# A change to a kernel

A Trainium2 kernel in Tile. Each change is traced through the code before it is run; then its result is given, and at the end why.

## The inputs

From the reference program:

~~~python
D_MODEL = 1024
BATCH = 1
SEQ = 1024
DEPTH = 1
CHUNK = 64
SGU_BLOCK = 128
SGU_WIDTH = D_MODEL
SGU_GROUPS = 8
SGU_GROUP_DIM = SGU_WIDTH // SGU_GROUPS
RWKV_HEAD = 64
RWKV_WIDTH = D_MODEL
RWKV_HEADS = RWKV_WIDTH // RWKV_HEAD
DECAY_LORA = max(32, int(round(1.8 * D_MODEL ** 0.5 / 32)) * 32)
ICLR_LORA = max(32, int(round(1.8 * D_MODEL ** 0.5 / 32)) * 32)
GATE_LORA = max(32, int(round(0.6 * D_MODEL ** 0.8 / 32)) * 32)
D_FF = int(round(8 * D_MODEL / 3 / 128)) * 128
CONV_WIDTH = 3
LN_EPS = 1e-5
GN_EPS = 64e-5
ALPHA = (2.0 * DEPTH) ** 0.25
BETA = (8.0 * DEPTH) ** -0.25
SHIFT_W = 3 * RWKV_WIDTH + DECAY_LORA + ICLR_LORA + GATE_LORA
IN_COLS = 2 * SGU_WIDTH + SHIFT_W + 2 * D_MODEL
IN_SPLITS = [SGU_WIDTH, 2 * SGU_WIDTH, 2 * SGU_WIDTH + SHIFT_W]
RWKV_SPLITS = [RWKV_WIDTH, 2 * RWKV_WIDTH, 3 * RWKV_WIDTH, 3 * RWKV_WIDTH + DECAY_LORA,
               3 * RWKV_WIDTH + DECAY_LORA + ICLR_LORA]
_first_inputs = setup_inputs
~~~

The reference program's inputs, by name, type and shape:

~~~text
x: float32 [1, 1024, 1024]
ln_in_g: float32 [1024]
ln_in_b: float32 [1024]
w_in: float32 [1, 1024, 7456]
b_gate: float32 [1, 2048]
mu_shift: float32 [1, 3360]
sgu_ln_g: float32 [1, 1024]
sgu_ln_b: float32 [1, 1024]
w_s: float32 [1, 8, 128, 128]
b_s: float32 [1, 8, 128]
w0: float32 [1, 1024]
w2: float32 [1, 64, 1024]
a0: float32 [1, 1024]
a2: float32 [1, 64, 1024]
g2: float32 [1, 160, 1024]
k_k: float32 [1, 1024]
k_a: float32 [1, 1024]
r_k: float32 [1, 16, 64]
lnx_g: float32 [1, 1024]
lnx_b: float32 [1, 1024]
w_o: float32 [1, 1024, 1024]
ln1_g: float32 [1, 1024]
ln1_b: float32 [1, 1024]
w_up: float32 [1, 1024, 5376]
conv_w: float32 [1, 3, 2688]
conv_b: float32 [1, 2688]
w_down: float32 [1, 2688, 1024]
ln2_g: float32 [1, 1024]
ln2_b: float32 [1, 1024]
~~~

## The kernel

This version passes the check below. Parts that the changes do not touch are left out, as marked.

~~~python
from contextlib import ExitStack
import numpy as np
import concourse.bass as bass
from concourse import mybir
from concourse._compat import with_exitstack
from concourse.masks import make_identity
F32 = mybir.dt.float32
F32R = mybir.dt.float32r
AF = mybir.ActivationFunctionType
ALU = mybir.AluOpType
AX = mybir.AxisListType
P = 128
D = 1024
S = 1024
HT = 512
KT = 8
NCH = 8
# ... lines 18 to 24 left out
DECAY_C = float(np.exp(-0.5))
# ... lines 26 to 28 left out
C_LNG, C_LNB, C_L1G, C_L1B = 99, 107, 115, 123
C_SLG, C_SLB = 131, 139
C_CW = 147
C_CB = C_CW + 3 * NF
NPAR = C_CB + NF
# ... lines 34 to 46 stand in the diff
    a_d = [dram.tile([4, NCH, 32, 32], F32, name=f"a_d{i}") for i in range(2)]
# ... lines 48 to 54 stand in the diff
    V.tensor_scalar(nkk, par[:, C_KK:C_KK + 8], -1.0, None, ALU.mult)
    oka = const.tile([P, 8], F32, name="oka")
    V.tensor_scalar(oka, par[:, C_KA:C_KA + 8], -0.5, 1.0, ALU.mult, ALU.add)
    hpar = const.tile([P, 40], F32, name="hpar")
    for i, b in enumerate((C_W0, C_A0, C_KA, C_BGA, C_BGB)):
        V.tensor_scalar(hpar[:, 8 * i:8 * i + 8], par[:, b:b + 8], 0.5, None, ALU.mult)
    half = const.tile([P, 1], F32, name="half")
    G.memset(half, 0.5)
    lnst = const.tile([P, KT, 2], F32, name="lnst")
    eps_ln = const.tile([P, 1], F32, name="eps_ln")
    G.memset(eps_ln, LN_EPS)
    eps_gn = const.tile([P, 1], F32, name="eps_gn")
    G.memset(eps_gn, GN_EPS)
    tri = const.tile([P, P], F32, name="tri")
    G.memset(tri, 0.0)
    G.memset(tri[0:64, 0:64], 1.0)
    G.memset(tri[64:128, 64:128], 1.0)
# ... lines 72 to 74 left out
    V.scalar_tensor_tensor(cm, tri, -1.0 / 64.0, ident, ALU.mult, ALU.add)
    ones = const.tile([P, P], F32, name="ones")
    G.memset(ones, 1.0)
    G.memset(tri, 1.0)
    for q in range(2):
        rs = slice(64 * q, 64 * q + 64)
        for js, op in ((slice(0, 64), ALU.is_gt), (slice(64, 128), ALU.is_ge)):
            G.affine_select(out=tri[rs, js], in_=tri[rs, js], pattern=[[1, 64]], compare_op=op,
                            fill=0.0, base=0, channel_multiplier=-1)
    smask = const.tile([P, P], F32, name="smask")
    G.memset(smask, 1.0)
    G.memset(smask.rearrange("p (c t) -> p c t", t=64)[:, :, 0:1], 0.0)
    def rstd_of(var, eps, scale=1.0, n=1, tag="rs"):
        s = tiny.tile([P, n], F32, name="rs_s", tag=tag + "s")
        A.activation(s, var, AF.Sqrt, bias=eps, scale=scale)
        r = tiny.tile([P, n], F32, name="rs_r", tag=tag + "r")
        V.reciprocal(r, s)
        return r
    def ln_stats(src):
        st = tiny.tile([P, 2, 6], F32, name="ln_st")
        for q in range(2):
            V.bn_stats(st[:, q, :], src[:, q * HT:(q + 1) * HT])
        mv = tiny.tile([P, 2], F32, name="ln_mv")
        V.bn_aggr(mv, st)
        return mv, rstd_of(mv[:, 1:2], eps_ln)
    def normalize(dst, src):
        mv, r = ln_stats(src)
        V.tensor_scalar(dst, src, mv[:, 0:1], r, ALU.subtract, ALU.mult)
    def split(hi, lo, raw, hi_eng="a", lo_eng="g"):
        if hi_eng == "a":
            A.copy(hi, raw)
        elif hi_eng == "g":
            G.tensor_copy(hi, raw)
        else:
            V.tensor_copy(hi, raw)
        (G if lo_eng == "g" else V).tensor_tensor(lo, raw, hi.bitcast(F32), ALU.subtract)
    def mm3(ps, lh, ll, rh, rl, first, last):
        T.matmul(ps, lh, rh, start=first, stop=False)
        T.matmul(ps, lh, rl, start=False, stop=False)
# ... lines 114 to 120 stand in the diff
    xh = [tpool.tile([P, KT, HT], F32R, name=f"xh{h}") for h in range(2)]
    xlo = [tpool.tile([P, KT, HT], F32R, name=f"xlo{h}") for h in range(2)]
    wp = st_w.enter_context(pool("wp", 2))
    sp = st_s.enter_context(pool("sp", 2))
# ... lines 125 to 131 stand in the diff
        return wh, wl
    def gemm(w, h, m=P, xs=None, ps=None, cs=slice(0, HT)):
        if ps is None:
            ps = ps_m.tile([P, HT], F32, name="ps")
        th, tl = (xh, xlo) if xs is None else xs
        for k in range(KT):
            mm3(ps[0:m, cs], w[0][:, k * P:k * P + m], w[1][:, k * P:k * P + m],
                th[h][:, k, cs], tl[h][:, k, cs], k == 0, k == KT - 1)
        return ps
    def shifted(pl, dst, ps, prev, mu, om, m=P):
        sh = pl.tile([P, HT + 1], F32, name="sh")
        if prev is None:
            G.memset(sh[0:m, 0:1], 0.0)
        else:
            G.tensor_copy(sh[0:m, 0:1], prev[0:m, :])
        A.mul(sh[0:m, 1:HT + 1], ps[0:m, :], mu[0:m])
        V.scalar_tensor_tensor(dst, ps[0:m, :], om[0:m], sh[0:m, 0:HT], ALU.mult, ALU.add)
        if prev is not None:
            return None
        cr = tiny.tile([P, 1], F32, name="shc")
        G.tensor_copy(cr[0:m, :], sh[0:m, HT:HT + 1])
        return cr
    lo_p = st_l.enter_context(pool("lora", 1))
    wst_w = lo_p.tile([P, S], F32R, name="wst_w")
    wst_a = lo_p.tile([P, S], F32R, name="wst_a")
    gd0 = lo_p.tile([P, S], F32, name="gd0")
    gd1 = lo_p.tile([96, S], F32R, name="gd1")
    rsel = lo_p.tile([P, 4], F32, name="rsel")
    V.tensor_reduce(rsel, ident.rearrange("p (u q) -> p q u", q=4), AX.X, ALU.add)
    rowm = lo_p.tile([P, 256], F32, name="rowm")
    G.memset(rowm, 0.0)
    for i in range(8):
        G.tensor_copy(rowm[:, 36 * i:36 * i + 4], rsel)
# ... lines 165 to 167 left out
    def lora(i, h, ps):
        hs = slice(h * HT, (h + 1) * HT)
        sl = gd0[:, hs] if i == 1 else sp.tile([P, HT], F32, name="gu")
        prevs[i] = shifted(aw, sl, ps, prevs[i], par[:, C_MUL + i:C_MUL + i + 1], omu[:, 24 + i:25 + i])
# ... lines 172 to 174 left out
        A.activation(sl[LO], sl[LO], AF.Tanh)
# ... lines 176 to 178 left out
    with ExitStack() as st:
        aw = st.enter_context(pool("aw", 1))
        ps_t = st.enter_context(pool("ps_ta", 4, PSUM))
        ps_v = st.enter_context(pool("ps_v", 2, PSUM))
        vh = [aw.tile([P, VW], F32R, name=f"vh{k}") for k in range(KT)]
# ... lines 184 to 190 stand in the diff
            Q = [slice(32 * q, 32 * q + 32) for q in range(3)]
            mc = slice(C_MUL + 2, C_MUL + 3)
            prev = None
            for h in range(2):
                hs = slice(h * HT, (h + 1) * HT)
                pt = ps_t.tile([P, 4, P], F32, name="pt")
                for n in range(4):
                    T.transpose(pt[Q[0], n, :], gdt[:, 4 * h + n, :], ident)
                sl = sp.tile([P, HT], F32, name="gu")[Q[0]]
                prev = shifted(aw, sl, pt.rearrange("p n t -> p (n t)"), prev, par[:, mc], omu[:, 26:27], 32)
# ... lines 201 to 204 left out
        def stage_v(n):
            h, off = n // 4, (n % 4) * P
            tg = aw.tile([P, D], F32, name="xt", bufs=5)
            for j in range(3):
                js = slice(j * VP, (j + 1) * VP)
                pv = ps_v.tile([P, VP], F32, name="pv")
                for k in range(KT):
                    mm3(pv, xh[h][:, k, off:off + P], xlo[h][:, k, off:off + P], vh[k][:, js], vl[k][:, js],
                        k == 0, k == KT - 1)
                w = min(D - j * VP, VP)
                A.activation(tg[:, j * VP:j * VP + w], pv[:, 0:w], AF.Gelu)
# ... lines 216 to 225 stand in the diff
            V.scalar_tensor_tensor(nm, mv[:, 0:1], -1.0, r, ALU.mult, ALU.mult)
            if n == 0:
                V.tensor_scalar(xt, xt, r, nm, ALU.mult, ALU.add)
            else:
                A.activation(xt, xt, AF.Identity, bias=nm, scale=r)
            return xt
        def ln_spread(n, xt):
            h, off = n // 4, (n % 4) * P
            for q in range(2):
                pt = ps_t.tile([P, 4, P], F32, name="pt")
                xf = sp.tile([P, HT], F32, name="fv").rearrange("p (k t) -> p k t", t=P)
                for k in range(4):
                    kk = 4 * q + k
                    T.transpose(pt[:, k, :], xt[:, kk * P:(kk + 1) * P], ident)
                for k in range(4):
                    gk = par[:, C_LNG + 4 * q + k:C_LNG + 4 * q + k + 1]
                    bk_ = par[:, C_LNB + 4 * q + k:C_LNB + 4 * q + k + 1]
                    if q:
                        A.activation(xf[:, k, :], pt[:, k, :], AF.Identity, bias=bk_, scale=gk)
                    else:
                        V.tensor_scalar(xf[:, k, :], pt[:, k, :], gk, bk_, ALU.mult, ALU.add)
                dh = xh[h][:, 4 * q:4 * q + 4, off:off + P]
                V.tensor_copy(dh, xf)
                (G).tensor_tensor(xlo[h][:, 4 * q:4 * q + 4, off:off + P], xf, dh.bitcast(F32), ALU.subtract)
# ... lines 250 to 252 left out
        for n in range(KT + SK):
            if n < KT:
                xts.append(ln_norm(n))
            for ch in (('l', '', '', 'l0', '1234', '56', '', '7') + ("",) * 12)[n]:
                if ch == "l":
                    wl_.append(load_w(T_L + len(wl_), lo_eng="g"))
# ... lines 259 to 264 left out
        for ch in "qvQvvvhvvvv":
# ... lines 266 to 277 left out
    with ExitStack() as st:
        ep = st.enter_context
# ... lines 280 to 286 left out
        def ftile(tag="f", dt=F32):
            return fp.tile([P, HT], dt, name=tag, tag=tag, bufs={"f": 5, "ff": 2}[tag])
# ... lines 289 to 291 left out
        HD = (slice(0, 64), slice(64, 128))
        AR = (slice(0, 4, 3), slice(1, 3))
        QD = [slice(32 * b, 32 * b + 32) for b in range(4)]
        yinv = [b1.tile([P, NCH, 2, 64], F32, name=f"yi{i}") for i in range(2)]
        for t in yinv:
            G.memset(t, 0.0)
        def c8(t):
            return t.rearrange("p (c t) -> p c t", t=64)
        def stage_g(p, nm):
            base, mc = {"k": (T_K, 1), "r": (T_R, 0), "v": (T_VAL, 2)}[nm]
            w = load_w(base + p)
            prev = None
            for h in range(2):
                ps = gemm(w, h)
                dst = b2p.tile([P, HT], F32, name="t_" + nm)
                prev = shifted(b1, dst, ps, prev, par[:, C_MUR + 8 * mc + p:C_MUR + 8 * mc + p + 1],
                               omu[:, 8 * mc + p:8 * mc + p + 1])
# ... lines 309 to 317 stand in the diff
                V.tensor_copy(wah, raw[:, 0:2, :])
                for i in range(2):
                    V.tensor_tensor(wal[HD[i]], raw[HD[i], i, :], wah[HD[i], i, :].bitcast(F32), ALU.subtract)
                V.tensor_copy(g1w, raw[0:96, 2, :])
                V.tensor_tensor(g1w[64:96], raw[64:96, 2, :], g1w[64:96].bitcast(F32), ALU.subtract)
                gen["lw", p] = wah, wal, g0w, g1w
        def head_sum(ps, t):
# ... lines 325 to 327 left out
            T.matmul(ps, bones, th, start=True, stop=False)
            T.matmul(ps, bones, tl, start=False, stop=True)
        def stage_a(p, h):
            pc = lambda base: par[:, base + p:base + p + 1]
            wah, wal = gen["lw", p][0:2]
            hs = slice(h * HT, (h + 1) * HT)
            r, k, v = gen["r", p, h], gen["k", p, h], gen["v", p, h]
            sq = ftile()
            A.activation(sq, k, AF.Square, scale=pc(C_KK))
            pk = ps_p.tile([P, HT], F32, name="pp")
# ... lines 338 to 351 stand in the diff
            psa = ps_p.tile([P, HT], F32, name="pp")
            for i, (ps, st_) in enumerate(((psw, wst_w), (psa, wst_a))):
                T.matmul(ps, wah[:, i, :], st_[:, hs], start=True, stop=False)
                T.matmul(ps, wal[HD[i]], st_[HD[i], hs], start=False, stop=True)
            cs = ftile()
            A.activation(cs, psw, AF.Tanh, bias=hpar[:, p:p + 1], scale=0.5)
            a = ftile()
            A.activation(a, psa, AF.Tanh, bias=hpar[:, 8 + p:9 + p], scale=0.5)
            A.activation(cs, cs, AF.Identity, bias=half, scale=0.5)
            for i in range(4):
                ss = slice(i * P, (i + 1) * P)
                V.tensor_tensor_scan(cs[:, ss], smask, cs[:, ss], 0.0, ALU.mult, ALU.add)
            gam = b2p.tile([P, NCH, 65], F32, name="gam")
            G.memset(gam[:, :, 0:1], 1.0)
            A.activation(gam[:, :, 1:65], c8(cs), AF.Exp, scale=-DECAY_C)
            gin = ftile()
            A.activation(gin, cs, AF.Exp, scale=DECAY_C)
# ... lines 369 to 371 left out
            V.scalar_tensor_tensor(t1, a, 1.0, kkn, ALU.add, ALU.mult)
            V.scalar_tensor_tensor(t1, t1, -0.5, sq, ALU.mult, ALU.mult)
# ... lines 374 to 376 left out
            for hd in range(2):
                rs = HD[hd]
                G.tensor_tensor(ar[rs, :, 3 - hd, :], c8(r)[rs], gam[rs, :, 1:65], ALU.mult)
# ... lines 380 to 382 left out
            nb = b2p.tile([P, NCH, 2, 64], F32, name="nb")
            for hd in range(2):
                rs = HD[hd]
                ot = HD[1 - hd]
                for q in range(2):
                    pg = ps_p.tile([P, 4, 2, 64], F32, name="pp")
                    for c in range(4):
                        T.matmul(pg[:, c, :, :], bk[rs, 4 * q + c, :, :], ar[rs, 4 * q + c, AR[hd], :],
                                 start=True, stop=True)
                    tb = tri.rearrange("p (o a t) -> p o a t", o=1, a=2).to_broadcast([P, 4, 2, 64])
                    cc = slice(4 * q, 4 * q + 4)
                    A.copy(nb[rs, cc, hd, :], pg[rs, :, 0, :])
                    V.tensor_tensor(nb[rs, cc, 1 - hd, :], pg[rs, :, 1, :], tb[rs, :, 1, :], ALU.mult)
# ... lines 396 to 402 stand in the diff
                for c in range(4):
                    T.transpose(pb[:, c, :], bk[:, 4 * q + c, :, :], ident)
                A.copy(bkt[:, 4 * q:4 * q + 4, :], pb)
            sv = b2p.tile([P, NCH, 2, 64], F32, name="sv")
            pv = ps_p.tile([P, 4, P], F32, name="pp")
            for c in range(4):
                T.matmul(pv[:, c, :], v[:, c * P:c * P + P], cm, start=True, stop=True)
            for hd in range(2):
                for q in range(2):
                    A.copy(sv[HD[1 - hd]].rearrange("p (c q) a i -> p c q a i", q=2)[:, :, q, hd, :],
                           pv[HD[q], :, HD[hd]])
            bo = ftile()
            A.mul(bo, r, pc(C_RK))
            G.tensor_tensor(bo, bo, kh, ALU.mult)
# ... lines 417 to 419 left out
            V.tensor_tensor(bv, psb, v, ALU.mult)
            gen["u", p, h] = (ar, bkt, sv, nb, gam, bv)
        def stage_b(p, h):
            nb = gen["u", p, h][3]
# ... lines 424 to 430 stand in the diff
            for s in range(31):
                m, n = s // 4 + 1, 31 - s
                tm = b1.tile([P, 80], F32, name="tm")
                tv = tm[:, 0:m * n].rearrange("u (i j) -> u i j", j=n)
                E.tensor_tensor(tv, yd[:, 0:m, s:s + 1].to_broadcast([P, m, n]),
                                da[:, s:s + 1, s + 1:32].to_broadcast([P, m, n]), ALU.mult)
                E.tensor_tensor(yd[:, 0:m, s + 1:32], yd[:, 0:m, s + 1:32], tv, ALU.add)
            x1 = b1.tile([P, NCH, 32], F32, name="x1")
            V.transpose(x1.rearrange("p c (i q) -> p i c q", q=4), yd)
            y3 = yinv[h]
            for b in range(4):
                V.transpose(y3[QD[b], :, b // 2, 32 * (b % 2):32 * (b % 2) + 32], x1[QD[b]])
            pr = ps_p.tile([P, NCH, 32], F32, name="pp")
            for c in range(NCH):
                for hd in range(2):
                    T.matmul(pr[QD[2 * hd + 1], c, :], nb[QD[2 * hd], c, hd, 32:64], x1[QD[2 * hd], c, :],
                             start=True, stop=True)
            for hd in range(2):
                G.memset(nb[HD[hd], :, hd, :], 0.0)
            rw = b1.tile([P, NCH, 32], F32, name="rw", tag="yd")
            for hd in range(2):
                A.copy(rw[QD[2 * hd + 1]], pr[QD[2 * hd + 1]])
            po = ps_p.tile([P, NCH, 32], F32, name="pp")
            for c in range(NCH):
                for hd in range(2):
                    T.matmul(po[QD[2 * hd], c, :], rw[QD[2 * hd + 1], c, :], y3[QD[2 * hd + 1], c, hd, 32:64],
                             start=True, stop=True)
            for hd in range(2):
                A.copy(y3[QD[2 * hd], :, hd, 32:64], po[QD[2 * hd]])
            gen["y3", p, h] = y3
        carry = {}
        def stage_chain(p, h):
            ar, bkt, sv, nb, gam, bv = gen["u", p, h]
# ... lines 464 to 472 left out
            for c in range(NCH):
                j, cc = divmod(c, 4)
                if cc == 0:
                    py = ps_y.tile([P, 4, 2, 64], F32, name="py")
# ... lines 477 to 493 left out
                if c == NCH - 1:
                    carry[p] = sm.tile([P, 64], F32, name="cr", bufs=1)
                for hd in range(2):
                    rs = HD[hd]
                    nxt = carry[p][rs, :] if c == NCH - 1 else sv[rs, c + 1, hd, :]
                    V.scalar_tensor_tensor(nxt, pst[rs, hd, :], gam[rs, c, 64:65], sgm[rs, :], ALU.mult, ALU.add)
                if cc == 3:
                    pq = py.rearrange("p (m q) a i -> p m q a i", q=2)
                    for hd in range(2):
                        for q in range(2):
                            A.copy(yt[HD[q], 2 * j:2 * j + 2, hd, :], pq[HD[1 - hd], :, q, hd, :])
            yq = ftile("ff")
            A.activation(yq, yn, AF.Square)
            ssq = tiny.tile([P, NCH], F32, name="ssq")
            V.tensor_reduce(ssq, c8(yq), AX.X, ALU.add)
# ... lines 509 to 511 left out
        def stage_fin(p, h):
            yn, (_, _, g0w, g1w), bv = gen["yn", p, h], gen["lw", p], gen["u", p, h][5]
            pc = lambda base: par[:, base + p:base + p + 1]
            hs = slice(h * HT, (h + 1) * HT)
            pt = ps_p.tile([P, HT], F32, name="pp")
            for i in range(4):
                T.transpose(pt[:, i * P:(i + 1) * P], yn[:, i * P:(i + 1) * P], ident)
            yf = ftile("ff")
            A.activation(yf, pt, AF.Identity, bias=pc(C_LB), scale=pc(C_LG))
            V.tensor_tensor(yf, yf, bv, ALU.add)
            psg = ps_p.tile([P, HT], F32, name="pp")
            T.matmul(psg, g0w, gd0[:, hs], start=True, stop=False)
            T.matmul(psg, g1w, gd1[:, hs], start=False, stop=True)
            yb = sp.tile([P, HT], F32, name="yb")
            V.tensor_tensor(yb, yf, psg, ALU.mult)
            gen["yb", p, h] = yb
# ... lines 528 to 536 stand in the diff
                gu = sp.tile([P, HT], F32, name="gu")
                A.activation(gu, pu, AF.Gelu)
                gus.append(gu)
# ... lines 540 to 546 stand in the diff
            gus, vts, wst, bsb = gen["sgu", p]
            wsT = wst
            G.memset(wsT[64:128, 0:64], 0.0)
            pr = ps_p.tile([P, P], F32, name="pp")
            T.matmul(pr, ones, wsT, start=True, stop=True)
            V.scalar_tensor_tensor(bsb, pr, par[:, C_SLB + p:C_SLB + p + 1], bsb, ALU.mult, ALU.add)
            for h in range(2):
                pz = ps_p.tile([P, 4, P], F32, name="pp")
                for n in range(4):
                    T.matmul(pz[:, n, :], vts[h][:, n, :], wsT, start=True, stop=True)
                z = stile()
                V.scalar_tensor_tensor(z.rearrange("p (n c) -> p n c", c=P), pz, par[:, C_SLG + p:C_SLG + p + 1],
                                       bsb.unsqueeze(1).to_broadcast([P, 4, P]), ALU.mult, ALU.add)
                G.tensor_tensor(gus[h], gus[h], z, ALU.mult)
        def stage_ga(p):
            gus = gen["sgu", p][0]
            wg = load_w(T_GA + p)
            for h in range(2):
                pg = gemm(wg, h)
                ga = stile()
                A.activation(ga, pg, AF.Tanh, bias=hpar[:, 24 + p:25 + p], scale=0.5)
                V.scalar_tensor_tensor(gus[h], ga, 1.0, gus[h], ALU.add, ALU.mult)
        def stage_gb(p):
            gus = gen["sgu", p][0]
            wb = load_w(T_GB + p)
            for h in range(2):
                pb = gemm(wb, h)
                gb = stile()
                A.activation(gb, pb, AF.Tanh, bias=hpar[:, 32 + p:33 + p], scale=0.5)
# ... lines 576 to 624 stand in the diff
        ps_o = st.enter_context(pool("ps_o", 3, PSUM))
        ps_t = st.enter_context(pool("ps_to", 3, PSUM))
        woh, wol = [None] * KT, [None] * KT
        for nm in "raw l0 l1 l2 l3 xf h7 h0 h1 h2 h3 h4 l4 l5 l6 h5 l7 h6".split():
            if nm == "raw":
                raws = [wop.tile([P, D], F32, name="wor", bufs=4) for _ in range(4)]
            elif nm == "xf":
                xfs = [wop.tile([P, 4, P], F32, name="xf2", bufs=2) for _ in range(2)]
            else:
                (woh if nm[0] == "h" else wol)[int(nm[1])] = wop.tile([P, D], F32R, name="wo" + nm)
# ... lines 635 to 641 stand in the diff
        load_wo((2, 3))
        if done["W"] == L:
            stage_ga(L)
        load_wo((4, 5))
        gus = stage_gb(L) if done["X"] == L else gen["sgu", L][0]
# ... lines 647 to 653 stand in the diff
        x1h = [xp.tile([P, KT, HT], F32R, name=f"x1h{h}") for h in range(2)]
        x1l = [xp.tile([P, KT, HT], F32R, name=f"x1l{h}") for h in range(2)]
        acc = [xp.tile([P, D], F32, name=f"acc{n}") for n in range(KT)]
        C7 = (KT - 1) * P
# ... lines 658 to 669 stand in the diff
            for j in range(2):
                js = slice(j * HT, (j + 1) * HT)
                po = ps_o.tile([P, HT], F32, name="po")
                for k in range(KT):
                    ks = slice(k * P, (k + 1) * P)
                    mm3(po, mh[:, ks], ml[:, ks], woh[k][:, js], wol[k][:, js], k == 0, k == KT - 1)
                V.scalar_tensor_tensor(acc[n][:, js], po, 0.5, acc[n][:, js], ALU.mult, ALU.add)
            normalize(acc[n], acc[n])
            if n == KT - 1:
                wg0, wv0 = load_w(0, w_up[0]), load_w(0, w_up[NF])
                up0 = [gemm(wg0, 0, xs=(x1h, x1l))]
            for q in range(2):
                pt = ps_t.tile([P, 4, P], F32, name="pt2")
                xf = xfs[q] if n == 0 else wop.tile([P, 4, P], F32, name="xf2", bufs=2)
                for k in range(4):
                    kk = 4 * q + k
                    T.transpose(pt[:, k, :], acc[n][:, kk * P:(kk + 1) * P], ident)
                for k in range(4):
                    kk = 4 * q + k
                    A.activation(xf[:, k, :], pt[:, k, :], AF.Identity, bias=par[:, C_L1B + kk:C_L1B + kk + 1],
                                 scale=par[:, C_L1G + kk:C_L1G + kk + 1])
# ... lines 691 to 693 left out
            if n == KT - 1:
                up0.append(gemm(wv0, 0, xs=(x1h, x1l)))
    st_s.close()
    with ExitStack() as st:
        ep = st.enter_context
        fw = ep(pool("fw", 2))
        fs = ep(pool("fs", 2))
        hp = ep(pool("hp", GRP + 1))
        ps_u = ep(pool("ps_u", 2, PSUM))
# ... lines 703 to 709 stand in the diff
            return wh, wl
        def up(w, h, own=False):
            return gemm(w, h, xs=(x1h, x1l), ps=ps_u.tile([P, HT], F32, name="pu") if own else None)
# ... lines 713 to 719 stand in the diff
            nm = tiny.tile([P, 1], F32, name="ln_nm", tag="rss")
            V.scalar_tensor_tensor(nm, mv[:, 0:1], -1.0, r, ALU.mult, ALU.mult)
            cut = HT if n < KT - 1 else 832
            for j, js in enumerate((slice(0, cut), slice(cut, D))):
                aj = acc[n][:, js]
                if j:
                    A.activation(aj, aj, AF.Identity, bias=nm, scale=r)
                    G.tensor_tensor(aj, aj, bc[0][:, js], ALU.mult)
                    G.tensor_tensor(aj, aj, bc[1][:, js], ALU.add)
# ... lines 729 to 735 stand in the diff
                wg = load2(w_up[f], "fu", 2) if f else wg0
                wv = load_w(0, w_up[NF + f]) if f else wv0
                wd.append(load2(w_dn[f * P:(f + 1) * P, :], "fd", GRP))
                th = hp.tile([P, S], F32R, name="th")
                tl = hp.tile([P, S], F32R, name="tl")
                gb = fs.tile([P, S + 2], F32, name="gb", bufs=1)
                G.memset(gb[:, 0:2], 0.0)
                cw = lambda i: par[:, C_CW + i * NF + f:C_CW + i * NF + f + 1]
                ts = []
                for h in range(2):
                    pg = up(wg, h, True) if f or h else up0[0]
                    A.copy(gb[:, 2 + h * HT:2 + (h + 1) * HT], pg)
                    t0 = fs.tile([P, HT], F32, name="t0", bufs=3)
                    A.activation(t0, pg, AF.Identity, bias=par[:, C_CB + f:C_CB + f + 1], scale=cw(2))
                    V.scalar_tensor_tensor(t0, gb[:, 1 + h * HT:1 + (h + 1) * HT], cw(1), t0, ALU.mult, ALU.add)
                    V.scalar_tensor_tensor(t0, gb[:, h * HT:(h + 1) * HT], cw(0), t0, ALU.mult, ALU.add)
                    A.activation(t0, t0, AF.Gelu)
                    ts.append(t0)
                for h in range(2):
# ... lines 755 to 758 left out
                    G.tensor_tensor(tl[:, hs], ts[h], th[:, hs].bitcast(F32), ALU.subtract)
                hh.append(th)
                hl.append(tl)
            if g == 0:
                bc = load_bc(2)
                for i in range(2):
                    A.mul(bc[i], bc[i], ALPHA)
                for n in range(KT):
                    V.tensor_tensor(acc[n], acc[n], bc[0], ALU.mult)
                    (V if n % 2 else G).tensor_tensor(acc[n], acc[n], bc[1], ALU.add)
            if g == NF // GRP - 1:
                bc = load_bc(4)
            for n in range(KT):
                ns = slice(n * P, (n + 1) * P)
                for j in range(2):
                    js = slice(j * HT, (j + 1) * HT)
# ... lines 775 to 793 left out
def _layout(inp):
    g = {k: np.asarray(v) for k, v in inp.items()}
    w_in = g["w_in"][0]
# ... lines 797 to 801 left out
    pars = [g["w0"], g["a0"], g["k_k"], g["k_a"], g["r_k"], g["lnx_g"], g["lnx_b"], g["b_gate"],
            mu, g["ln_in_g"], g["ln_in_b"], g["ln1_g"], g["ln1_b"],
            g["sgu_ln_g"], g["sgu_ln_b"], cw[0], cw[1], cw[2], g["conv_b"]]
    rows = [g["ln_in_g"], g["ln_in_b"], g["ln1_g"][0], g["ln1_b"][0],
# ... lines 806 to 808 left out
    lor = np.stack([np.tile(w2, (2, 1)), np.tile(a2, (2, 1)), np.tile(g2[P:160], (4, 1)), g2[0:P]])
    return [
        c(g["x"][0]),
        c(np.concatenate([_col_tiles(c(q)) for q in parts], 0)),
        c(np.concatenate([w_in[:, 1024:2048], sh[:, 3328:3360]], 1)),
        c(np.concatenate([_cols(q) for q in pars], 1)),
# ... lines 815 to 822 left out
def kernel(**inputs):
# ... lines 824 to 827 left out
    arrays, args = {}, []
    for i, a in enumerate(_layout(inputs)):
        arrays[f"in_{i}_dram"] = a
        args.append(nc.dram_tensor(f"in_{i}_dram", a.shape, mybir.dt.from_np(a.dtype), kind="ExternalInput").ap())
    args.append(nc.dram_tensor("out_0_dram", (S, D), F32, kind="ExternalOutput").ap())
# ... lines 833 to 836 left out
~~~

## The check

Each version is built for the chip and then run in the instruction-level simulator with its race detector on. The run must end, and the outputs must be finite and agree with the reference within bounds. A version can fail by a data race, a semaphore race, a deadlock, NaN or inf, wrong values, a read of memory that it has not written, or a refusal by the build. The simulator fills memory that was never written with NaN and refuses most reads of bytes that still belong to an earlier tile. Tile gives a tile its slot at its first write; tiles of one tag take their slots in the order in which the code first writes them, while other ready work may be reordered; a deadlock over slots is found when the kernel is built.

## Change 1, to the kernel above

~~~diff
--- before.py
+++ after.py
@@ -34,13 +34,176 @@
 T_U, T_R, T_K, T_VAL, T_L, T_GA, T_GB = 0, 8, 16, 24, 32, 34, 42
 VW = 1056
 VP = VW // 3
+class Recorded:
+    def __init__(self, weave, eng, key):
+        self.w, self.eng, self.key = weave, eng, key
+    def __getattr__(self, op):
+        fn = getattr(self.eng, op)
+        return lambda *a, **k: self.w.add(self.key, op, fn, a, k)
+class Op:
+    __slots__ = ("key", "op", "call", "prio", "cost", "lat", "table", "deps", "users", "left", "ready", "seq", "out", "at")
+class WovenPool:
+    def __init__(self, weave, guard, bufs):
+        self.w, self.guard, self.bufs, self.seen = weave, guard, bufs, {}
+    def __enter__(self):
+        self.real = self.guard.__enter__()
+        return self
+    def __exit__(self, *a):
+        return self.guard.__exit__(*a)
+    def tile(self, shape, dt, name, tag=None, bufs=None):
+        kw = {} if bufs is None else {"bufs": bufs}
+        t = self.real.tile(shape, dt, name=name, **kw, **({} if tag is None else {"tag": tag}))
+        line = self.seen.setdefault(tag or name, [])
+        line.append(t.tensor.name)
+        n = bufs or self.bufs
+        if len(line) > n:
+            self.w.before[t.tensor.name] = line[-1 - n]
+        return t
+class Weave:
+    ENG = {"T": mybir.EngineType.PE, "V": mybir.EngineType.DVE, "A": mybir.EngineType.Activation,
+           "G": mybir.EngineType.Pool, "S": mybir.EngineType.SP}
+    TABLE = {AF.Gelu: "g", AF.Sqrt: "s", AF.Tanh: "e", AF.Exp: "e"}
+    def __init__(self, tc):
+        self.tc, self.on, self.ops, self.before, self.prio = tc, False, [], {}, 0
+    def pool(self, guard, bufs):
+        return WovenPool(self, guard, bufs)
+    def enter(self, ctx, guard, bufs):
+        return ctx.enter_context(self.pool(guard, bufs))
+    def add(self, key, op, fn, a, k):
+        if not self.on:
+            return fn(*a, **k)
+        aps = [q for q in (*a, *k.values()) if isinstance(q, bass.AP)]
+        o = Op()
+        o.key, o.op, o.call, o.prio = key, op, (fn, a, k), self.prio
+        if callable(o.prio):
+            o.prio = o.prio(key)
+        o.out = aps[0]
+        o.table = next((self.TABLE[q] for q in a if isinstance(q, AF) and q in self.TABLE), None) if key == "A" else None
+        o.cost, o.lat = self.cost(key, op, aps, a)
+        o.deps, o.users, o.seq = set(), [], len(self.ops)
+        self.ops.append((o, aps[:1], aps[1:]))
+    @staticmethod
+    def cost(key, op, aps, a):
+        n = int(np.prod(aps[0].shape[1:]))
+        if op == "dma_start":
+            return 60, 2000 + aps[0].size() * 4 / 150
+        if key == "T":
+            if aps[1].dtype == F32R:
+                c = 233 * n / 512
+            elif aps[1].shape[0] == 32:
+                c = 50
+            else:
+                c = (1 if op == "transpose" else 2) * max(85 if n <= 64 else 111, 0.87 * n)
+            return max(c, 30), 200
+        if key == "A":
+            return 150 + 0.95 * n, 100
+        if key == "V":
+            src = int(np.prod(aps[1].shape[1:])) if len(aps) > 1 else n
+            k = max(n, src)
+            if op in ("tensor_copy", "tensor_scalar", "tensor_scalar_max", "memset", "reciprocal"):
+                return 150 + 0.8 * k, 100
+            if op == "transpose":
+                return 435, 100
+            if op == "tensor_tensor_scan":
+                return 190 + 1.7 * k, 100
+            return 190 + (1.05 if k < 512 else 1.3) * k, 100
+        if op == "memset":
+            return 80 + 0.9 * n, 100
+        return (200 + n if op == "tensor_copy" else 270 + 2.15 * n), 100
+    @staticmethod
+    def cells(ap):
+        t = ap.tensor
+        if ap.space == bass.MemoryType.DRAM:
+            return 15, None
+        width = int(np.prod(t.shape[1:]))
+        (step, cnt), rest = ap.ap[0], ap.ap[1:]
+        p0, f0 = divmod(int(ap.offset), width)
+        quads = sum(1 << q for q in range(p0 // 32, (p0 + cnt - 1) // 32 + 1))
+        idx = np.array([f0])
+        for st, c in rest:
+            if st:
+                idx = (idx[:, None] + np.arange(c)[None, :] * st).ravel()
+        m = np.zeros(width, bool)
+        m[idx] = True
+        return quads, m
+    def link(self):
+        seen, every, last = {}, {}, {}
+        for o, outs, ins in self.ops:
+            if o.key == "T" and o.op == "matmul" and not o.call[2]["start"]:
+                ins = ins + outs
+            mine = {}
+            for aps, wr in ((ins, 0), (outs, 1)):
+                for ap in aps:
+                    mine.setdefault(ap.tensor.name, []).append((wr, *self.cells(ap)))
+            for name, acc in mine.items():
+                log = seen.setdefault(name, ([], []))
+                for wr, q, m in acc:
+                    for old in (log[0], log[1]) if wr else (log[1],):
+                        for p, pq, pm in old:
+                            if p is not o and q & pq and (m is None or pm is None or (m & pm).any()):
+                                o.deps.add(p)
+                    log[wr].append((o, q, m))
+                if o.key == "T" and any(ap.tensor.name == name for ap in outs):
+                    if name in last:
+                        o.deps.add(last[name])
+                    last[name] = o
+                every.setdefault(name, []).append(o)
+        for name, ops in every.items():
+            gone = every.get(self.before.get(name), ())
+            for o in ops:
+                o.deps.update(p for p in gone if p.seq < o.seq)
+        for o, _, _ in self.ops:
+            o.deps.discard(o)
+            for p in o.deps:
+                p.users.append(o)
+    def order(self):
+        free = dict.fromkeys("TVAGS", 0.0)
+        table, todo = None, {k: [] for k in "TVAGS"}
+        for o, _, _ in self.ops:
+            o.left, o.ready = len(o.deps), 0.0
+            if not o.left:
+                todo[o.key].append(o)
+        out = []
+        while any(todo.values()):
+            best = None
+            for k, lst in todo.items():
+                if lst:
+                    t = max(free[k], min(o.ready for o in lst))
+                    if best is None or t < best[0]:
+                        best = t, k
+            t, k = best
+            o = min((o for o in todo[k] if o.ready <= t), key=lambda o: (o.prio, o.seq))
+            todo[k].remove(o)
+            c = o.cost
+            if k == "A" and o.table and o.table != table:
+                table, c = o.table, c + 1283
+            o.at = t
+            free[k] = t + c
+            out.append(o)
+            for u in o.users:
+                u.left -= 1
+                u.ready = max(u.ready, t + c + (o.lat if u.key != k or o.op == "dma_start" else 0))
+                if not u.left:
+                    todo[u.key].append(u)
+        assert len(out) == len(self.ops)
+        return out
+    def emit(self):
+        self.on = False
+        self.link()
+        with self.tc.manual_schedule(engines=set(self.ENG.values())):
+            for o in self.order():
+                fn, a, k = o.call
+                fn(*a, **k)
+        self.ops = []
 @with_exitstack
 def hybrid_block(ctx: ExitStack, tc, x, w_in, w_v, pars, rows, bs, ws, lor, w_o, w_up, w_dn, out):
     nc = tc.nc
-    V, A, G, T = nc.vector, nc.scalar, nc.gpsimd, nc.tensor
+    W = Weave(tc)
+    V, A, G, T, SY = (Recorded(W, e, n) for e, n in ((nc.vector, "V"), (nc.scalar, "A"), (nc.gpsimd, "G"),
+                                                    (nc.tensor, "T"), (nc.sync, "S")))
     const = ctx.enter_context(tc.tile_pool(name="const", bufs=1))
     dram = ctx.enter_context(tc.tile_pool(name="dram", bufs=1, space=bass.MemoryType.DRAM))
-    tiny = ctx.enter_context(tc.tile_pool(name="tiny", bufs=4))
+    tiny = W.enter(ctx, tc.tile_pool(name="tiny", bufs=4), 4)
     v_d = dram.tile([KT, P, KT, P], F32, name="v_d")
     m_d = dram.tile([KT, P, S], F32, name="m_d")
     q_d = [dram.tile([2, HT], F32, name=f"q_d{i}") for i in range(4)]
@@ -48,7 +211,7 @@
     ident = const.tile([P, P], F32, name="ident")
     make_identity(nc, ident)
     par = const.tile([P, NPAR], F32, name="par")
-    nc.sync.dma_start(par, pars)
+    SY.dma_start(par, pars)
     omu = const.tile([P, 27], F32, name="omu")
     V.tensor_scalar(omu, par[:, C_MUR:C_MUR + 27], -1.0, 1.0, ALU.mult, ALU.add)
     nkk = const.tile([P, 8], F32, name="nkk")
@@ -114,7 +277,7 @@
         T.matmul(ps, ll, rh, start=False, stop=last)
     def pool(name, bufs, space=None, side=None):
         kw = {} if space is None else {"space": space}
-        return tc.tile_pool(name=name, bufs=bufs, side=side, reuse_waits="tile", **kw)
+        return W.pool(tc.tile_pool(name=name, bufs=bufs, side=side, reuse_waits="tile", **kw), bufs)
     PSUM = bass.MemoryType.PSUM
     st_w, st_s, st_t, st_m, st_l = (ExitStack() for _ in range(5))
     tpool = st_t.enter_context(pool("tpool", 1, side="right"))
@@ -125,7 +288,7 @@
     ps_m = st_m.enter_context(pool("ps_m", 2, PSUM))
     def load_w(t, src=None, lo_eng="g"):
         wr = wp.tile([P, D], F32, name="wr", bufs=1)
-        nc.sync.dma_start(wr, w_in[t] if src is None else src)
+        SY.dma_start(wr, w_in[t] if src is None else src)
         wh = wp.tile([P, D], F32R, name="wh")
         wl = wp.tile([P, D], F32R, name="wl")
         split(wh, wl, wr, lo_eng=lo_eng)
@@ -184,7 +347,7 @@
         vl = [aw.tile([P, VW], F32R, name=f"vl{k}") for k in range(KT)]
         def load_v(k):
             raw = aw.tile([P, VW], F32, name="vraw", bufs=2)
-            nc.sync.dma_start(raw, w_v[k * P:(k + 1) * P, :])
+            SY.dma_start(raw, w_v[k * P:(k + 1) * P, :])
             split(vh[k], vl[k], raw, hi_eng="va"[k % 2], lo_eng="v")
         gdt = aw.tile([P, KT, VW - D], F32, name="gdt")
         def lora_g():
@@ -216,10 +379,10 @@
                 if w < VP:
                     V.tensor_copy(gdt[:, n, :], pv[:, w:VP])
             normalize(tg, tg)
-            nc.scalar.dma_start(v_d[:, :, n, :].rearrange("c p x -> p c x"), tg.rearrange("p (c x) -> p c x", x=P))
+            A.dma_start(v_d[:, :, n, :].rearrange("c p x -> p c x"), tg.rearrange("p (c x) -> p c x", x=P))
         def ln_norm(n):
             xt = aw.tile([P, D], F32, name="xt", bufs=5)
-            nc.sync.dma_start(xt, x[n * P:(n + 1) * P, :])
+            SY.dma_start(xt, x[n * P:(n + 1) * P, :])
             mv, r = ln_stats(xt)
             rs_, nm = lnst[:, n, 0:1], lnst[:, n, 1:2]
             G.tensor_copy(rs_, r)
@@ -309,9 +472,9 @@
                 gen[nm, p, h] = dst
             if nm == "v":
                 raw = wp.tile([P, 3, P], F32, name="lraw", tag="wr", bufs=1)
-                nc.sync.dma_start(raw, lor[p][:, 0:3, :])
+                SY.dma_start(raw, lor[p][:, 0:3, :])
                 g0w = b2p.tile([P, P], F32, name="g0w")
-                nc.sync.dma_start(g0w, lor[p][:, 3, :])
+                SY.dma_start(g0w, lor[p][:, 3, :])
                 wah = b1.tile([P, 2, P], F32R, name="wah")
                 wal = b1.tile([P, P], F32R, name="wal")
                 g1w = b2p.tile([96, P], F32R, name="g1w")
@@ -338,14 +501,14 @@
             head_sum(pk, sq)
             A.copy(sq, pk)
             for hd in range(2):
-                nc.sync.dma_start(q_d[h][hd:hd + 1], sq[64 * hd:64 * hd + 1, :])
+                SY.dma_start(q_d[h][hd:hd + 1], sq[64 * hd:64 * hd + 1, :])
             rc = tiny.tile([P, 8], F32, name="rc")
-            nc.sync.dma_start(rc, q_d[h].rearrange("h (t e) -> (h t) e", e=8))
+            SY.dma_start(rc, q_d[h].rearrange("h (t e) -> (h t) e", e=8))
             V.tensor_scalar_max(rc, rc, 1e-24)
             V.reciprocal(rc, rc)
-            nc.sync.dma_start(q_d[2 + h].rearrange("h (t e) -> (h t) e", e=8), rc)
+            SY.dma_start(q_d[2 + h].rearrange("h (t e) -> (h t) e", e=8), rc)
             for hd in range(2):
-                nc.sync.dma_start(sq[HD[hd]], q_d[2 + h][hd:hd + 1].partition_broadcast(64))
+                SY.dma_start(sq[HD[hd]], q_d[2 + h][hd:hd + 1].partition_broadcast(64))
             kkn = ftile()
             V.tensor_scalar(kkn, k, nkk[:, p:p + 1], None, ALU.mult)
             psw = ps_p.tile([P, HT], F32, name="pp")
@@ -396,7 +559,7 @@
                     V.tensor_tensor(ar[ot, cc, AR[hd], :], pg[ot], tb[ot], ALU.mult)
             i = h
             for b in range(4):
-                nc.sync.dma_start(a_d[i][b].rearrange("c s t -> s c t"), nb[QD[b], :, b // 2, 32 * (b % 2):32 * (b % 2) + 32])
+                SY.dma_start(a_d[i][b].rearrange("c s t -> s c t"), nb[QD[b], :, b // 2, 32 * (b % 2):32 * (b % 2) + 32])
             bkt = b2p.tile([P, NCH, P], F32, name="bkt")
             for q in range(2):
                 pb = ps_p.tile([P, 4, P], F32, name="pp")
@@ -424,7 +587,7 @@
             i = h
             da = b1.tile([P, 32, 32], F32, name="da")
             for q in range(4):
-                nc.sync.dma_start(da[q::4], a_d[i].rearrange("b c s t -> (b c) s t"))
+                SY.dma_start(da[q::4], a_d[i].rearrange("b c s t -> (b c) s t"))
             yd = b1.tile([P, KT, 32], F32, name="yd")
             E = V
             V.tensor_copy(yd, rowm)
@@ -528,9 +691,9 @@
         def stage_u(p):
             wu = load_w(T_U + p)
             wst = sp.tile([P, P], F32, name="wst", bufs=1)
-            nc.scalar.dma_start(wst, ws[p])
+            A.dma_start(wst, ws[p])
             bsb = sp.tile([P, P], F32, name="bsb", bufs=1)
-            nc.scalar.dma_start(bsb, bs[p:p + 1, :].partition_broadcast(P))
+            A.dma_start(bsb, bs[p:p + 1, :].partition_broadcast(P))
             gus = []
             for h in range(2):
                 pu = gemm(wu, h)
@@ -540,7 +703,7 @@
             vts = []
             for h in range(2):
                 vt = sp.tile([P, HT], F32, name="fv").rearrange("p (n c) -> p n c", c=P)
-                nc.scalar.dma_start(vt, v_d[p][:, 4 * h:4 * h + 4, :])
+                A.dma_start(vt, v_d[p][:, 4 * h:4 * h + 4, :])
                 vts.append(vt)
             gen["sgu", p] = gus, vts, wst, bsb
         def stage_z(p):
@@ -576,49 +739,53 @@
                 V.scalar_tensor_tensor(gb, gb, 1.0, gen["yb", p, h], ALU.add, ALU.mult)
                 V.tensor_tensor(gus[h], gus[h], gb, ALU.add)
                 if p + 1 < NPAIR:
-                    nc.scalar.dma_start(m_d[p][:, h * HT:(h + 1) * HT], gus[h])
+                    A.dma_start(m_d[p][:, h * HT:(h + 1) * HT], gus[h])
             return gus
         NU = 2 * NPAIR
+        W.on = True
+        tick = [0]
+        def at(u, cls, fn, *args):
+            tick[0] += 1
+            n = 10 ** 6 + tick[0]
+            W.prio = (lambda key: n if key == "T" else 100 * u + 3) if cls is None else 100 * u + cls
+            return fn(*args)
         for nm in "krv":
-            stage_g(0, nm)
+            at(-1, None, stage_g, 0, nm)
         for ch in "aAbkr":
             if ch == "a":
-                stage_a(0, 0)
+                at(-1, 20, stage_a, 0, 0)
             elif ch == "A":
-                stage_a(0, 1)
+                at(-1, 21, stage_a, 0, 1)
             elif ch == "b":
-                stage_b(0, 0)
+                at(-1, 10, stage_b, 0, 0)
             elif ch in "krv":
-                stage_g(1, ch)
+                at(-1, None, stage_g, 1, ch)
         def run(ch, u):
             p, h = divmod(u, 2)
             if ch == "C":
-                with tc.high_priority(600):
-                    stage_chain(p, h)
+                at(u, 0, stage_chain, p, h)
             elif ch == "B" and u + 1 < NU:
-                with tc.high_priority(1500):
-                    stage_b(*divmod(u + 1, 2))
+                at(u, 10, stage_b, *divmod(u + 1, 2))
             elif ch == "A" and u + 2 < NU:
-                with tc.high_priority(1500):
-                    stage_a(*divmod(u + 2, 2))
+                at(u, 20, stage_a, *divmod(u + 2, 2))
             elif ch == "F":
-                with tc.high_priority(200):
-                    stage_fin(p, h)
+                at(u, 5, stage_fin, p, h)
             elif ch == "v" and p + 1 < NPAIR:
-                stage_g(p + 1, "v")
+                at(u, None, stage_g, p + 1, "v")
             elif ch in "kr" and p + 2 < NPAIR:
-                stage_g(p + 2, ch)
+                at(u, None, stage_g, p + 2, ch)
             elif ch in "UWZX":
                 q = done[ch]
                 if q < NPAIR and (q < done["X"] + 1 and q < p + 1 if ch != "X" else ("yb", q, 1) in gen):
                     done[ch] += 1
-                    {"U": stage_u, "W": stage_ga, "Z": stage_z, "X": stage_gb}[ch](q)
+                    at(u, 30 if ch == "Z" else None, {"U": stage_u, "W": stage_ga, "Z": stage_z, "X": stage_gb}[ch], q)
         done = dict.fromkeys("UWZX", 0)
         for u in range(NU):
-            for ch in (("CXvUABWZF", "ABrCWFXk")[u] if u < 2 else "ACFkBrZW" if u % 2 else "CvXUABF"):
+            for ch in ("CFBArXkW" if u == 1 else "CFvUBAZW" if u == 0 else "CFBAkrZW" if u % 2 else "CFvXUBA"):
                 run(ch, u)
         for ch in "UZ":
             run(ch, NU - 1)
+        W.emit()
     st_l.close()
     with ExitStack() as st:
         wop = st.enter_context(pool("wop", 1))
@@ -635,7 +802,7 @@
         def load_wo(ks):
             for k in ks:
                 wr = raws[k] if k < 4 else wop.tile([P, D], F32, name="wor", bufs=4)
-                nc.sync.dma_start(wr, w_o[k * P:(k + 1) * P, :])
+                SY.dma_start(wr, w_o[k * P:(k + 1) * P, :])
                 split(woh[k], wol[k], wr, hi_eng="v" if k % 2 else "a", lo_eng="v" if k % 2 else "g")
         L = NPAIR - 1
         load_wo((0, 1))
@@ -647,7 +814,7 @@
         load_wo((6, 7))
         bx = [wop.tile([P, D], F32, name="wor", bufs=4) for i in range(2)]
         for i in range(2):
-            nc.scalar.dma_start(bx[i], rows[i:i + 1, :].partition_broadcast(P))
+            A.dma_start(bx[i], rows[i:i + 1, :].partition_broadcast(P))
             A.mul(bx[i], bx[i], ALPHA)
         st_t.close()
         xp = ctx.enter_context(pool("xp", 1, side="right"))
@@ -658,12 +825,12 @@
         for n in range(KT):
             h, off = n // 4, (n % 4) * P
             mr = wp.tile([P, KT, P], F32, name="wr", bufs=1)
-            nc.sync.dma_start(mr[:, 0:KT - 1, :], m_d[0:KT - 1, :, n * P:(n + 1) * P].rearrange("k p t -> p k t"))
+            SY.dma_start(mr[:, 0:KT - 1, :], m_d[0:KT - 1, :, n * P:(n + 1) * P].rearrange("k p t -> p k t"))
             mh = wp.tile([P, D], F32R, name="wh")
             ml = wp.tile([P, D], F32R, name="wl")
             split(mh[:, 0:C7], ml[:, 0:C7], mr.rearrange("p k t -> p (k t)")[:, 0:C7], lo_eng="v")
             split(mh[:, C7:D], ml[:, C7:D], gus[h][:, off:off + P], hi_eng="v", lo_eng="v")
-            nc.scalar.dma_start(acc[n], x[n * P:(n + 1) * P, :])
+            A.dma_start(acc[n], x[n * P:(n + 1) * P, :])
             A.activation(acc[n], acc[n], AF.Identity, bias=lnst[:, n, 1:2], scale=lnst[:, n, 0:1])
             G.tensor_tensor(acc[n], acc[n], bx[0], ALU.mult)
             G.tensor_tensor(acc[n], acc[n], bx[1], ALU.add)
@@ -703,7 +870,7 @@
         ps_d = ep(pool("ps_d", 4, PSUM))
         def load2(src, nm, bufs):
             wr = fw.tile([P, D], F32, name="wr2")
-            nc.sync.dma_start(wr, src)
+            SY.dma_start(wr, src)
             wh = fw.tile([P, D], F32R, name=nm + "h", bufs=bufs)
             wl = fw.tile([P, D], F32R, name=nm + "l", bufs=bufs)
             split(wh, wl, wr)
@@ -713,7 +880,7 @@
         def load_bc(i0):
             bc = [fs.tile([P, D], F32, name=f"bf{i}", bufs=1) for i in range(2)]
             for i in range(2):
-                nc.scalar.dma_start(bc[i], rows[i0 + i:i0 + i + 1, :].partition_broadcast(P))
+                A.dma_start(bc[i], rows[i0 + i:i0 + i + 1, :].partition_broadcast(P))
             return bc
         def finish(n, bc):
             mv, r = ln_stats(acc[n])
@@ -729,7 +896,7 @@
                 else:
                     V.scalar_tensor_tensor(aj, aj, mv[:, 0:1], bc[0][:, js], ALU.subtract, ALU.mult)
                     V.scalar_tensor_tensor(aj, aj, r, bc[1][:, js], ALU.mult, ALU.add)
-                nc.sync.dma_start(out[n * P:(n + 1) * P, js], aj)
+                SY.dma_start(out[n * P:(n + 1) * P, js], aj)
         for g in range(NF // GRP):
             hh, hl, wd = [], [], []
             for f in range(g * GRP, (g + 1) * GRP):
~~~

### Trace

1. The diff, hunk by hunk.
- New classes. `Recorded` intercepts engine calls. `WovenPool` maps each tile to the tile `bufs` places earlier under its tag (`before`). `Weave` records ops, links dependencies, list-schedules them and replays them inside `tc.manual_schedule` on all five engines.
- `V, A, G, T, SY` become `Recorded`; `tiny` is wrapped with 4 bufs.
- `pool()` returns a `WovenPool`, for SBUF and PSUM pools alike.
- Every `nc.sync.dma_start` and `nc.scalar.dma_start` becomes `SY.`/`A.dma_start`, with the same operands.
- Main loop: `W.on = True`, `at()` priorities replace `tc.high_priority`, new stage strings, `W.emit()` at the end.
- Tail hunks: DMA renames only. No shapes, bufs or semaphores are edited.

2. Outside the recorded region. `add` returns `fn(*a, **k)` while `on` is false, so the renamed DMAs pass through. Does every `tile()` call fit `tile(shape, dt, name, tag, bufs)`? Each printed call passes `name=`. `const` and `dram` stay unwrapped. Calls in omitted lines cannot be checked.

3. Does recording raise? `T.matmul` ops read `o.call[2]["start"]`, and every printed matmul passes `start=` as a keyword. Transposes are skipped by `o.op == "matmul"`. `G.memset` has one AP and its cost uses only `n`. `cells` for `pr[QD[1], c, :]`: width 256, offset 32·256+32c, so p0=32, quads=0b10, columns 32c..32c+31, inside the mask. Every dependency has a lower `seq`, so the graph is acyclic and the length assert holds.

4. Does the replay keep RAW/WAR/WAW order? `link` makes reads depend on `log[1]` and writes on both logs. `order()` appends an op only at `left == 0`, so the emitted order is topological.
- DRAM (`q_d`, `a_d`, `m_d`, `v_d`) returns `15, None`, a whole-tensor conflict.
- Accumulating matmuls add `outs` to `ins`, and `last[name]` chains PE writes into one PSUM tile.
- `da[q::4]`: p0=q, cnt=32, the step is ignored, so the write is marked quads=1 for q=0 and 0b11 for q=1..3, although it spans all four quadrants. Its reader `da[:, s:s+1, s+1:32]` has quads 15 and overlaps every write, which restores the edge.
- `tensor_tensor_scan(cs, smask, cs, ...)` lists `cs` as both out and in.
Tile then derives semaphores from this replayed order, and the order is a valid one.

5. Slot order. `before` makes each op on tile N depend on earlier-recorded ops of tile N−bufs. That covers the old tile only if all of its ops are recorded before the new tile's first write, so the recorded strings decide. `NPAIR` is omitted; `L = NPAIR - 1` and `KT - 1` rows of `m_d` give 8. Recorded sequence:
- prologue: g0(k,r,v), a(0,0), a(0,1), b(0,0), g1k, g1r
- u0 `CFvUBAZW`: C00 F00 g1v U0 b01 a10 Z0 W0
- u1 `CFBArXkW`: C01 F01 b10 a11 g2r X0 g2k; W is skipped because q=1 is not below p+1=1
- u2 `CFvXUBA`: C10 F10 g2v; X is skipped because `("yb",1,1)` is absent; U1 b11 a20
- u3 `CFBAkrZW`: C11 F11 b20 a21 g3k g3r Z1 W1
- u4: C20 F20 g3v X1 U2 b21 a30
- u14: C70 F70 X6 U7 b71
- u15: C71 F71 Z7 W7; the trailing "UZ" does nothing. X7 runs in the tail through `done["X"] == L`.
Every `gen[...]` key exists before use. For example `("lw",1)` comes from g1v in u0, ahead of a10.

6. `wah`/`wal` in `b1`. They are written in g(p+1)v and read in stage_a. a01 precedes g1v, a11 (u1) precedes g2v (u2), and a21 precedes g3v. One slot would do. `g0w`/`g1w` in `b2p`: `g0w(0)` is read by F01 (u1) after g1v (u0), which needs two slots. g2v in u2 follows F01, and g3v follows F11, so two slots are enough.

7. `sp` has 2 bufs.
- `gu`: U1 (u2) follows X0 (u1), and U2 follows X1 inside u4.
- `yb`: F10 takes the slot of `yb(0,0)`, which X0 read in u1. F11 (u3) takes the slot of `yb(0,1)`, also already read. F20 opens u4 as `C F v X`, and its tile is two behind `yb(1,0)`, which X1 reads later in the same string.

Is this a slot cycle? Order of `yb` writes: 00, 01, 10, 11, 20. With 2 slots, `yb(2,0)` needs the slot of `yb(1,0)`. The reader is `V.scalar_tensor_tensor(gb, gb, 1.0, gen["yb", p, h], ...)` in X1, recorded after F20. The filter `p.seq < o.seq` drops that reader from the dependencies of `V.tensor_tensor(yb, yf, psg, ALU.mult)`.

8. The old even string was `CvXUABF`, with X ahead of F, so the new string inverts that pair. Both ops sit on VectorE. Which is emitted first? F20 has priority 405. X1's non-PE ops have 100·4+3 = 403. Both wait in `todo["V"]`, and the pick is by modelled ready time first.
- F20's `yb` write needs C20, the 8-chunk serial chain, which itself needs b20 from u3, plus PE transposes at priority 405.
- X1's read needs `load_w(T_GB+1)` and a gemm of 24 matmuls. Those PE ops have priority 10⁶+tick, behind g3k, g3r, W1 and g3v in tick order.
- `wr` (1 buf) and `wh`/`wl` (2 bufs) chain those loads through `before`. X1's weights therefore follow g3v's raw load and `lraw`.
- Each projection costs 48 matmuls × 233 ns ≈ 11 µs on PE. X1's h=0 gemm follows about 44 µs of lower-tick gemm work recorded in u3 and u4.
- The chain path C11→b20→C20 includes b's 62 VectorE ops of about 250 ns (≈15 µs), DMA round trips and two chains.
The printed lines do not settle which comes first. The same unlinked pair recurs at u6, u8, u10, u12 and u14, six times in all.

9. Following the bad order. If `yb(2,0)` is emitted on VectorE before X1's read of `yb(1,0)`, its first write waits for the slot's release. The release needs X1's read, which stands behind it in the VectorE queue. The Trainium skill, "PSUM — Partial Sum Buffer", states that this queue is strict FIFO. The emitted order is what `manual_schedule` is given, so the cycle is a slot deadlock found at build.

10. Remaining tags. `nb`, `bkt`, `sv`, `gam` of a(u+2) reuse the slots of unit u, and C(u) precedes A in every string. `bv` is read by F(u), also ahead of A. `t_k`: g1k follows a00 and a01, and g2k follows a11 in u1. `t_v(0,1)` is last read in a01. The bufs of `b1`, `b2p`, `fp`, `ps_p` and `ps_y` are in omitted lines. `da` and `rw` (tag `yd`) are read entirely inside their own stage_b.

11. Weighing. Data order is preserved (step 4), and no new operand is introduced. The one open fault is the `yb` slot: in six even units F's write is recorded ahead of the X read that frees its slot, and `link` holds no edge between them. A pass needs X to be emitted first in all six, and no printed line forces that; priority 403 against 405 acts only when both are ready. The chain side has PE priority over the gemms that X waits behind, so at least one inversion is likely. The forecast is a slot deadlock at build.

Verdict before the run: it deadlocks (chance of passing: 36 in 100).

### Result

The version deadlocked.

~~~text
DeadlockException: Deadlock detected!
Tile yb_2298 (needed by I-6823, InstTensorTensor from kernel.py::196) is waiting for a slot of tag 'yb' (without tag= or offset=, a tile's tag is its name) of pool 'sp' (bufs=2); all of that tag's slots are held by yb_2002, yb_2147.
If the tiles on a line above must be live at the same time, raise bufs= for their tag or give some of them another tag.
  line 1000, in kernel: with _tile.TileContext(nc) as tc:
~~~

## Trying a fix

Steps 7 to 9 found this fault: `yb_2298` is an even unit's `yb`, I-6823 its InstTensorTensor, and `yb_2002` and `yb_2147` likely the pair that X still reads. The even string must record X before F; that one string mends all six units.

~~~diff
--- before.py
+++ after.py
@@ -782,5 +782,5 @@
         done = dict.fromkeys("UWZX", 0)
         for u in range(NU):
-            for ch in ("CFBArXkW" if u == 1 else "CFvUBAZW" if u == 0 else "CFBAkrZW" if u % 2 else "CFvXUBA"):
+            for ch in ("CFBArXkW" if u == 1 else "CFvUBAZW" if u == 0 else "CFBAkrZW" if u % 2 else "CXFvUBA"):
                 run(ch, u)
         for ch in "UZ":
~~~

X(p-1) is now recorded before F writes `yb(p,0)`, so `before` and `link` order X's read ahead of the write. X stays ahead of U, which reuses `gu`, and F stays ahead of v and A, which reuse `g0w` and likely `bv`. X needs only the previous pair's `yb`, recorded by the end of the odd unit before. The risk is a second slot fault in left-out tags or bufs, or a race that the deadlock hid. Chance of passing: 77 in 100.

The patched version stopped with an error in the simulator.

~~~text
RuntimeError: Attempt to read from psum tensor py_1649 but that data is in the middle of an accumulation group. 
~~~

### A second try, on top of the first

The slot deadlock is gone; a fault that it hid shows. `py_1649` is a `[P, 4, 2, 64]` tile, 2 KiB, one whole bank. The copies at `cc == 3` are recorded after all four chunks, but each reads one `q` and `hd`: `pq[HD[1 - hd], :, q, hd, :]` covers chunks 0 and 2, or 1 and 3. `cells` gives such a read edges only to matmuls on those columns, so `order` may emit it while the group that holds them, likely stopped only by chunk 3 in the left-out lines, awaits its stop. Tile orders accesses by bank, but only as `emit` replays them. The first change's column mask set this off. A repair can keep recorded order between PE writes and other engines' accesses per PSUM tile, both ways; `cells` serves all tiles.

~~~diff
--- before.py
+++ after.py
@@ -114,5 +114,5 @@
     def cells(ap):
         t = ap.tensor
-        if ap.space == bass.MemoryType.DRAM:
+        if ap.space in (bass.MemoryType.DRAM, bass.MemoryType.PSUM):
             return 15, None
         width = int(np.prod(t.shape[1:]))
~~~

Every PSUM access now conflicts with the whole tile, so a read waits for all matmuls recorded before it, and no later group opens ahead of it. All new edges run from a lower to a higher `seq`, so the graph stays acyclic, and no bytes are added. The risks are that the open group came from something in the left-out chain lines, or that the altered order meets a further slot or race fault. Chance of passing: 77 in 100.

The patched version passed the check.

The last run confirms that both edits together pass the check; the first alone does not pass, the second alone was not run, and the patched version was not run on a chip. The patch removes both failures of the check. The Trainium skill, "PSUM — Partial Sum Buffer", says that the hardware allows a synchronised read of a partial sum in the middle of a group, so the second failure is not shown to be one that a chip would meet. The whole-tile rule adds some order: partial-bank overlap in `order` is given up; edges to open groups alone would be narrower. "must record X before F" is too strong: an edge in `link` from X's read to F's write could do too. "X needs only the previous pair's `yb`" leaves out `gus`, which earlier stages must have recorded too, as they have. "Every PSUM access now conflicts" is false for two reads. The second try rests on matmuls in left-out lines: which group was open is inferred, and the edit drops the quadrant test as well as the column mask, so the runs do not show which of the two let the read through.

## Why change 1 failed

Where both stand on one engine in a fixed order, a tile's first write must be emitted after the last read of the tile whose slot it takes, and `before` with `p.seq < o.seq` can see only readers already recorded. Before the change `"CvXUABF"` had X before F, but no fixed order was given for the engines, so that order was not what kept the `yb` pair from deadlock.

The second rule is the check's: it refuses a read of PSUM data that it counts as in the middle of an accumulation group. That the group of the bytes read awaited chunk 3's stop is inferred; the message does not say it. Before the change Tile, ordering by bank, worked from program order.

On a chip. The build stops while the instructions are being ordered, so no program exists and nothing reaches a chip.

The trace in hindsight. The forecast of a slot deadlock was right, by the real cause. Step 7 decided it and step 9 carried it to the build. The result settles the doubt of steps 8 and 11: in at least one even unit the write was emitted ahead of the read; the message does not name which. The next run contradicts step 4's "the order is a valid one" and step 11's "The one open fault": edges drawn by overlap of quadrants and columns did not keep a read of `py` out of what the check counts as an open group. Step 5 inferred `NPAIR` as 8 from other lines, steps 6 and 10 rested on left-out bufs, step 8's timing was an estimate from the cost model, and step 9 assumed that `manual_schedule` keeps the emitted order. The patched version passed with X recorded ahead of F and PSUM tiles treated whole.

To carry over. When stages are reordered in a kernel replayed under a fixed per-engine order, list each tag's writes and last reads in the new order and check that a tile's first write follows the last use of the tile whose slot it takes. Check too whether a home-made slot dependency skips readers recorded later, and whether a home-made overlap test keeps PSUM reads clear of what the check counts as an open accumulation group, which may be wider than the bytes read.
